# A change to a kernel

A Trainium2 kernel in raw Bass. Each change is traced through the code before it is run; then its result is given, and at the end why.

## The inputs

From the reference program:

~~~python
D_MODEL = 1024
BATCH = 1
SEQ = 256
DEPTH = 2
GRID_W = 64
CTX_LEN = 256
N_MIXERS = 2
EPS = 1e-6
MLA_HEADS = 16
Q_LORA = 512
KV_LORA = 256
QK_NOPE = 64
QK_ROPE = 32
V_HEAD = 64
ROPE_THETA = 10000.0
Q_BLOCK = 128
SSD_EXPAND = 2
SSD_INNER = SSD_EXPAND * D_MODEL
SSD_HEADDIM = 64
SSD_HEADS = SSD_INNER // SSD_HEADDIM
SSD_GROUPS = 4
SSD_STATE = 128
SSD_CONV = 5
SSD_CONV_DIM = SSD_INNER + 2 * SSD_GROUPS * SSD_STATE
SSD_IN_DIM = SSD_INNER + SSD_CONV_DIM + 2 * SSD_HEADS
CHUNK = 128
FFN_HIDDEN = ((8 * D_MODEL // 3 + 255) // 256) * 256
kernel_name = "hybrid_mla_ssd_diffusion_block"
_drawn_inputs = setup_inputs
def setup_inputs(seed: int = 0) -> dict:
    key = jax.random.key(seed)
    ks = jax.random.split(key, 32)
    NA = (DEPTH + 1) // 2
    NB = DEPTH // 2
    f32 = jnp.float32
    nrm = lambda k, shape, s: jax.random.normal(k, shape, f32) * s
    gain = lambda k, shape: 1.0 + 0.02 * jax.random.normal(k, shape, f32)
    dt0 = jnp.exp(jax.random.uniform(ks[22], (NB, 2, SSD_HEADS), f32, math.log(1e-3), math.log(1e-1)))
    return {
        "x": nrm(ks[0], (BATCH, SEQ, D_MODEL), 1.0),
        "c": nrm(ks[1], (BATCH, D_MODEL), 1.0),
        "ctx": nrm(ks[2], (BATCH, CTX_LEN, D_MODEL), 1.0),
        "c_ctx": nrm(ks[3], (D_MODEL,), 1.0),
        "ada_w": nrm(ks[4], (DEPTH, D_MODEL, 6 * D_MODEL), D_MODEL ** -0.5),
        "ada_b": nrm(ks[5], (DEPTH, 6 * D_MODEL), 0.02),
        "norm_mix": gain(ks[6], (DEPTH, D_MODEL)),
        "norm_ffn": gain(ks[7], (DEPTH, D_MODEL)),
        "ffn_w1": nrm(ks[8], (DEPTH, D_MODEL, FFN_HIDDEN), D_MODEL ** -0.5),
        "ffn_w3": nrm(ks[9], (DEPTH, D_MODEL, FFN_HIDDEN), D_MODEL ** -0.5),
        "ffn_w2": nrm(ks[10], (DEPTH, FFN_HIDDEN, D_MODEL), FFN_HIDDEN ** -0.5),
        "mla_w_in": nrm(ks[11], (NA, D_MODEL, Q_LORA + KV_LORA + QK_ROPE), D_MODEL ** -0.5),
        "mla_q_norm": gain(ks[12], (NA, Q_LORA)),
        "mla_w_uq": nrm(ks[13], (NA, Q_LORA, MLA_HEADS * (QK_NOPE + QK_ROPE)), Q_LORA ** -0.5),
        "mla_kv_norm": gain(ks[14], (NA, KV_LORA)),
        "mla_w_ukv": nrm(ks[15], (NA, KV_LORA, MLA_HEADS * (QK_NOPE + V_HEAD)), KV_LORA ** -0.5),
        "mla_w_o": nrm(ks[16], (NA, MLA_HEADS * V_HEAD, D_MODEL), (MLA_HEADS * V_HEAD) ** -0.5),
        "ssd_w_in": nrm(ks[17], (NB, D_MODEL, SSD_IN_DIM), D_MODEL ** -0.5),
        "ssd_conv_w": nrm(ks[18], (NB, SSD_CONV, SSD_CONV_DIM), SSD_CONV ** -0.5),
        "ssd_conv_b": nrm(ks[19], (NB, SSD_CONV_DIM), 0.02),
        "ssd_dt_bias": dt0 + jnp.log(-jnp.expm1(-dt0)),
        "ssd_a_log": jnp.log(jax.random.uniform(ks[20], (NB, 2, SSD_HEADS), f32, 1.0, 16.0)),
        "ssd_d": gain(ks[21], (NB, SSD_HEADS)),
        "ssd_norm": gain(ks[23], (NB, SSD_INNER)),
        "ssd_w_o": nrm(ks[24], (NB, SSD_INNER, D_MODEL), SSD_INNER ** -0.5),
        "final_norm": gain(ks[25], (D_MODEL,)),
    }
def setup_inputs(seed=0):
    import zlib
    import numpy as np
    out = dict(_drawn_inputs(seed))
    spreads = {}
    factors = {'norm_mix': 4.543,
     'norm_ffn': 2.882,
     'mla_q_norm': 8.0,
     'mla_kv_norm': 8.0,
     'ssd_conv_b': 25.156,
     'ssd_d': 64.0,
     'ssd_norm': 36.174,
     'final_norm': 8.308}
    for name, (base, spread) in spreads.items():
        noise = np.random.default_rng([zlib.crc32(name.encode()), seed]).standard_normal(out[name].shape)
        drawn = base * np.exp(spread * noise) if base else spread * noise
        out[name] = __import__('jax').numpy.asarray(drawn.astype(out[name].dtype))
    for name, factor in factors.items():
        out[name] = (out[name] * factor).astype(out[name].dtype)
    return out
~~~

## The kernel

This version passes the check below. Parts that the changes do not touch are left out, as marked.

~~~python
import numpy as np
D = 1024
CTX = 256
LAT = 256
TOK = CTX + LAT
KD = D // 128
HEADS = 16
ROPE = 32
QKD = 96
KQ = 512 // 128
KKV = 256 // 128
HID = 2816
KH = HID // 128
# ... lines 14 to 17 left out
INNER = 2048
KI = INNER // 128
EPS = 1e-6
GRID_W = 64
PAR = {}
# ... lines 23 to 40 left out
SO = ZS + 16
F1 = SO + 2 * KD
# ... lines 43 to 50 left out
RING = 4
# ... lines 52 to 68 left out
NORM_K = [8, 2, 4, 8, 8, 0, 8, 8]
SPLIT = {3: (5, 6, 7), 4: (7,)}
NB = [sum(k for v, k in enumerate(NORM_K[:w]) if v not in SPLIT and v != 2) for w in range(len(NORM_K) + 1)]
DONE = [len([v for v in range(w) if v not in SPLIT]) for w in range(len(NORM_K) + 1)]
# ... lines 73 to 82 left out
ADD1, ADD2, ADD3, ADD4 = 11, 20, 28, 36
# ... lines 84 to 90 left out
def program(nc, a, out):
# ... lines 92 to 96 left out
    MUL, ADD, SUB = ALU.mult, ALU.add, ALU.subtract
    ds = bass.ds
    with ExitStack() as fixed:
        def sb(name, shape, dt=f32, stack=fixed):
            return stack.enter_context(nc.sbuf_tensor(name, shape, dt))
        def sem(name):
            return fixed.enter_context(nc.semaphore(name))
        X = sb("residual", [128, KD, TOK])
        raw = [sb(f"raw{i}", [128, 1024]) for i in range(RING)]
        wh = [sb(f"w_hi{i}", [128, 1024], f32r) for i in range(RING)]
        wl = [sb(f"w_lo{i}", [128, 1024], f32r) for i in range(RING)]
        T = sb("scratch", [128, 8, 512])
# ... lines 109 to 115 left out
        mod = [sb(f"mod{i}", [128, 48, 2]) for i in range(2)]
        gain = [sb(f"gain{i}", [128, 8, 2]) for i in range(4)]
        crow = sb("silu_c_rows", [128, 2, 1024])
        eps_q = sb("eps_q", [128, 1])
        bank = [fixed.enter_context(nc.psum_tensor(f"bank{i}", [128, 512], f32)) for i in range(8)]
# ... lines 121 to 124 left out
        with ExitStack() as ph:
            Hmh, Hml = (sb(f"mla_h_{p}", [128, KD, TOK], f32r, ph) for p in ("hi", "lo"))
# ... lines 127 to 131 left out
            cnh, cnl = (sb(f"c_normed_{p}", [128, KQ + KKV, TOK], f32r, ph) for p in ("hi", "lo"))
# ... lines 133 to 136 left out
            q_root, q_scale, q_neg = (sb(f"q_{p}", [128, 4], f32, ph) for p in ("root", "scale", "neg"))
            probs = sb("probs", [128, 3, 512], f32, ph)
            P2, rtmp = (T[:, 5:8, :], probs), T[:, 4, 0:LAT]
            PT = sb("probs_t", [128, 6, 256], f32, ph)
            mx, nm, ssum, rs_ = (sb(f"softmax_{p}", [128, 4], f32, ph) for p in ("max", "negmax", "sum", "inv"))
            def halves(O, j, u, r):
                return O[64 * u:64 * u + 64, ds(j, 1), :].rearrange("p o (s h t) -> p (o s) h t", s=2, h=2)[:, :, r, :]
        with ExitStack() as ph:
            H0h, H0l = (sb(f"ffn0_h_{p}", [128, KD, TOK], f32r, ph) for p in ("hi", "lo"))
            U0h, U0l = (sb(f"ffn0_hidden_{p}", [128, KH, TOK], f32r, ph) for p in ("hi", "lo"))
            vec_w = [T[:, 4 + 2 * r:6 + 2 * r, :].rearrange("p a n -> p (a n)") for r in range(2)]
            vec_prod = sb("matvec_products", [128, 1024], f32, ph)
        with ExitStack() as ph:
            et = misc
            cbf, cbb = X[:, :, 0:128], X[:, :, 128:256]
            with ExitStack() as ph2:
                H1h, H1l = (sb(f"ssd_h_{p}", [128, KD, TOK], f32r, ph2) for p in ("hi", "lo"))
# ... lines 154 to 157 left out
            with ExitStack() as ph2:
                hf = sb("h_space", [128, 2 * KD, TOK], f32, ph2)
                xs2 = sb("xs", [128, 3, GW], f32, ph2)
                hst = sb("state", [128, 2, 2, GW], f32, ph2)
            with ExitStack() as ph2:
                Hyh, Hyl = (sb(f"y_{p}", [128, KI, LAT], f32r, ph2) for p in ("hi", "lo"))
            sb("ssd_space", [128, 12304], f32, ph)
            with ExitStack() as ph2:
                ysplit = sb("y_split", [128, 4, INNER], f32r, ph2)
            xtok = sb("x_tok", [128, 4, INNER], f32, ph)
            Bt = sb("B_tok", [128, 4, GROUPS, 128], f32, ph)
            CT = sb("C_T", [128, GROUPS, LAT], f32, ph)
            zs = sb("z_gate", [128, KI, LAT], f32, ph)
            dt = sb("dt", [128, 4, 64], f32, ph)
            dtA = sb("dtA", [128, 4, 64], f32, ph)
            w6 = sb("state_w", [128, 6, SH], f32, ph)
            E = sb("decay", [128, GH, 128], f32, ph)
            Y = sb("y_tok", [128, 4, GW], f32, ph)
            def squared(g):
                return crow[:, 0 if g == 0 else 1, :]
            def hyh(k):
                at = GW * (k // 4) + LAT * (k % 2)
                return ysplit[:, k % 4 // 2, at:at + LAT]
            def hyl(k):
                at = GW * (k // 4) + LAT * (k % 2)
                return ysplit[:, 2 + k % 4 // 2, at:at + LAT]
            xsf = (T[:, 0, :], T[:, 1, :], tab[:, TAB["cos"]:NTAB], xs2[:, 0, :], xs2[:, 1, :], xs2[:, 2, :])
            def mask_at(d_):
                return hf[:, 0:KD, 128 * d_:128 * d_ + 128]
# ... lines 187 to 195 stand in the diff
        ones_set, silu_c = sem("ones_set"), sem("silu_c_done")
        ada_first = [sem(f"ada_first{i}") for i in range(ADA0 // 2)]
        ada_used = sem("ada_used")
        crow_in, crow_silu, vec_used, vec_out, vec_bias = (sem(x) for x in ("crow_in", "crow_silu", "vec_used", "vec_out", "vec_bias"))
        vec_in = [sem(f"vec_in{i}") for i in range(2)]
        row_cp, row_tr, mod_ev, mod_done = sem("row_copied"), sem("row_turned"), sem("mod_out"), sem("mod_done")
        sq_ready, sq_used, root, inv = sem("sq_ready"), sem("sq_used"), sem("rms_root"), sem("rms_inv")
        x_sq, gate_sq, gate_acc, sum_done = (sem(x) for x in ("x_squared", "gate_squared", "gate_summed", "sum_done"))
        nx, nodd = sem("over_rms"), sem("normed_odd")
        nv, nhi, nlo = sem("normed"), sem("normed_hi"), sem("normed_lo")
        proj_out = sem("proj_out")
        kr_part, kr_done = sem("kr_part"), sem("kr_done")
        q_nope, q_raw, q_ctx, q_perm, rope_part, q_rope = (sem(x) for x in ("q_nope", "q_raw", "q_ctx", "q_swapped", "rope_part", "q_roped"))
        cq_lo, kr_cp, q_rcp = sem("cq_lo"), sem("kr_copied"), sem("q_rcp")
        k_mm, k_out, v_out, v_mm = sem("k_mm"), sem("k_out"), sem("v_out"), sem("v_mm")
        dt_cp, dt_tr = sem("dt_copied"), sem("dt_turned")
        s_mm, maxed, nmax, exp_done, rcp, p_norm = (sem(x) for x in ("scores_mm", "maxed", "negmax", "exp_done", "sum_inv", "p_norm"))
        pt_mm, pt_out, o_mm, o_hi, o_lo = (sem(x) for x in ("pt_mm", "pt_out", "o_mm", "o_hi_", "o_lo_"))
        added, half_out = sem("added"), sem("half_out")
        h_sq, h_sum, h_root, h_inv, h_nv, h_nx, h_odd, h_hi, h_lo = (sem(x) for x in (
            "half_squared", "half_summed", "half_root", "half_inv", "half_normed", "half_over_rms", "half_odd", "half_hi", "half_lo"))
        silu_done, hid_f, hid_hi, hid_lo = (sem(x) for x in ("silu_done", "hid_f", "hid_hi", "hid_lo"))
        up_zero, conv_up, conv_init, conv_tap, conv_y, conv_tr, conv_ev, bt_cp = (sem(x) for x in (
            "up_zero", "conv_up", "conv_init", "conv_tap", "conv_y", "conv_tr", "conv_ev", "bt_copied"))
        dt_dve, dt_act, cum_mm, cum_exp = (sem(x) for x in ("dt_dve", "dt_act", "cum_mm", "cum_exp"))
        w6_done = sem("state_w_done")
        cb_mm, cb_done = sem("cb_mm"), sem("cb_done")
        xs_f, st_mm = sem("xs_f"), sem("states_mm")
        st_cp, st_dec, st_sum, off_mm = (sem(x) for x in ("st_copied", "st_dec", "st_sum", "off_mm"))
        mk_f, mk_b, dec_mm, dec_exp, gb, gd, wf = (sem(x) for x in (
# ... lines 226 to 231 stand in the diff
        out_done, stored = sem("out_done"), sem("stored")
        block = fixed.enter_context(nc.Block())
        @block.sync
        def _(sp):
            def load(n, s, dst_cols, src):
                if late(n, RING):
                    sp.wait_ge(w_lo, n - RING + 1)
                sp.dma_start(raw[s % RING][:, 0:dst_cols], src).then_inc(raw_loaded[s % RING], 16)
            def one(name, t):
                return a[name][ds(t, 1), :, :].rearrange("o p n -> (o p) n")
# ... lines 242 to 251 left out
            sp.dma_start(X[:, :, :], a["xT"]).then_inc(x_in, 16)
# ... lines 253 to 337 left out
            sp.wait_ge(stored, 16 * KD)
        @block.gpsimd
        def _(pool):
# ... lines 341 to 344 left out
            def accumulate(w, n):
                b = SQ[w]
                pool.wait_ge(sum_done, DONE[w])
                for k in range(1, pooled(w)):
# ... lines 349 to 352 left out
                    nc.gpsimd.tensor_tensor(T[:, ACC[w], 0:n], before, T[:, (b + k) % 2, 0:n], ADD).then_inc(sq_used, 2 if k == 1 else 1)
            def over_rms(w, src, c0, c1):
                pool.wait_ge(inv, DONE[w] + 1)
                for k in range(1, NORM_K[w], 2):
                    if k >= 5:
                        pool.wait_ge(nlo, NB[w] + k - 3)
                    nc.gpsimd.tensor_tensor(T[:, 6 + k // 2 % 2, 0:c1 - c0], src(k), T[:, 5, 0:c1 - c0], MUL).then_inc(nx, 1)
            def over_rms_half(w):
                for h, (_, c0, c1) in enumerate(HALF):
                    b = 2 * (w - 3) + h
                    pool.wait_ge(h_inv, b + 1)
                    for k in range(1, KD, 2):
                        if k >= 5:
                            pool.wait_ge(h_lo, 8 * b + k - 3)
                        nc.gpsimd.tensor_tensor(T[:, 6 + k // 2 % 2, c0:c1], X[:, k, c0:c1], T[:, 5, c0:c1], MUL).then_inc(h_nx, 1)
# ... lines 368 to 382 left out
            pool.wait_ge(hid_lo, KH)
            accumulate(4, TOK)
            over_rms_half(4)
            pool.wait_ge(added, ADD2)
            pool.wait_ge(w_used, BC)
# ... lines 388 to 424 left out
            def add_skip(m):
# ... lines 426 to 429 left out
                nc.gpsimd.tensor_tensor(y, y, T[:, 7, :], ADD).then_inc(yx, 1)
            pool.wait_ge(w_used, ZS)
# ... lines 432 to 444 left out
            for m in range(8):
                skip_x(m)
                if m < 5:
                    weigh_x(m + 3)
                add_skip(m)
                if m < 5:
                    backward(m + 3)
                    mask_forward(m + 3)
                if m in (5, 7):
                    pool.wait_ge(gate_sq, 2 if m == 5 else 3)
                    if m == 7:
                        pool.wait_ge(gate_acc, 1)
                    nc.gpsimd.tensor_tensor(squared(0), squared(0), squared(1), ADD).then_inc(gate_acc, 1)
            accumulate(6, LAT)
            over_rms(6, lambda k: X[:, k, CTX:TOK], CTX, TOK)
            accumulate(7, LAT)
        @block.scalar
        def _(act):
            A = nc.scalar.activation
            def hi(n, s):
                if isinstance(n, int) and n >= NBLK:
                    return
                act.wait_ge(raw_loaded[s % RING], 4 * (n - s % RING) + 16)
                if late(n, RING):
                    act.wait_ge(w_used, n - RING + 1)
                c = COLS[s]
                A(wh[s % RING][:, 0:c], raw[s % RING][:, 0:c], ACT.Copy).then_inc(w_hi, 1)
            def square(w, k, src):
# ... lines 473 to 475 left out
                else:
                    act.wait_ge(sum_done, DONE[w])
                A(T[:, m % 2, 0:src.shape[-1]], src, ACT.Square).then_inc(sq_ready, 1)
            def squares(w, m, q0, c0):
                act.wait_ge(added, q0 + m + 1)
                square(w, m, X[:, m, c0:TOK])
            def rms(w, n, dim):
                act.wait_ge(sum_done, DONE[w] + 1)
                if w >= 1:
                    act.wait_ge(inv, DONE[w])
                A(T[:, 4, 0:n], bank[NORM_BANK[w]][:, 0:n], ACT.Sqrt, bias=eps[:, 0:1], scale=1.0 / dim).then_inc(root, 1)
            def sqrt_table(i):
                A(spare[:, i:i + 1], eps[:, 0:1], ACT.Sqrt)
            def square_half(w, i, m, h, count):
                act.wait_ge(added, count)
                _, c0, c1 = HALF[h]
                A(T[:, SQ_AT[w, m], c0:c1], X[:, m, c0:c1], ACT.Square).then_inc(h_sq, 1)
            def rms_half(w, h):
                _, c0, c1 = HALF[h]
                act.wait_ge(h_sum, 2 * (w - 3) + h + 1)
                A(T[:, 4, c0:c1], bank[6 + h][:, 0:256], ACT.Sqrt, bias=eps[:, 0:1], scale=1.0 / D).then_inc(h_root, 1)
            def his_half(w, h, ks, hdst, gn, shift):
                m, c0, c1 = HALF[h]
                b = 2 * (w - 3) + h
                for k in ks:
                    if k % 2 == 0:
                        act.wait_ge(h_nv, 4 * b + k // 2 + 1)
                        A(hdst[:, k, c0:c1], T[:, 2 + k // 2 % 2, c0:c1], ACT.Identity, bias=shift(k, m)).then_inc(h_hi, 1)
                    else:
                        act.wait_ge(h_nx, 4 * b + k // 2 + 1)
                        v = T[:, 6 + k // 2 % 2, c0:c1]
                        A(v, v, ACT.Identity, bias=shift(k, m), scale=gn(k, m)).then_inc(h_odd, 1)
                        act.wait_ge(h_odd, 4 * b + k // 2 + 1)
                        A(hdst[:, k, c0:c1], v, ACT.Copy).then_inc(h_hi, 1)
# ... lines 510 to 527 left out
            def his(w, groups, hdst, shift, ks=None):
                t0 = groups[0][1]
                for k in ks or range(NORM_K[w]):
                    act.wait_ge(nv, NB[w] + k + 1)
# ... lines 532 to 538 left out
            def his_shared(w, groups, hdst, gn, shift):
                t0, t1 = groups[0][1], groups[-1][2]
                for k in range(NORM_K[w]):
                    if k % 2 == 0:
                        act.wait_ge(nv, NB[w] + k + 2)
                        for m, c0, c1 in groups:
                            v = T[:, 2 + k // 2 % 2, c0 - t0:c1 - t0]
                            if shift is None:
                                ins = A(hdst(k, c0, c1), v, ACT.Copy)
                            else:
                                ins = A(hdst(k, c0, c1), v, ACT.Identity, bias=shift(k, m))
                    else:
                        act.wait_ge(nx, ODD[w] + k // 2 + 1)
                        for m, c0, c1 in groups:
                            v = T[:, 6 + k // 2 % 2, c0 - t0:c1 - t0]
                            if shift is None:
                                ins = A(v, v, ACT.Copy, scale=gn(k, m))
                            else:
                                ins = A(v, v, ACT.Identity, bias=shift(k, m), scale=gn(k, m))
                        ins.then_inc(nodd, 1)
                        act.wait_ge(nodd, ODD[w] + k // 2 + 1)
                        ins = A(hdst(k, t0, t1), T[:, 6 + k // 2 % 2, 0:t1 - t0], ACT.Copy)
                    ins.then_inc(nhi, 1)
            act.wait_ge(par_in, 16)
            act.wait_ge(ones_set, 1)
            A(scm[:, :, 0:2].rearrange("p k s -> p s k"), par[:, 0:16].rearrange("p (s k) -> p s k", s=2), ACT.Silu).then_inc(silu_c, 1)
# ... lines 565 to 567 left out
            for k in range(KD):
                A(T[:, k, :], X[:, k, :], ACT.Square).then_inc(x_sq, 1)
# ... lines 570 to 577 left out
            A(crow[:, :, :], crow[:, :, :], ACT.Silu).then_inc(crow_silu, 1)
            whole = [(0, 0, TOK)]
            for t in range(7):
                act.wait_ge(w_used, IN + t + 1)
                if t == 2:
                    A(kf[64:96, 0, :], bank[0][64:96, :], ACT.Copy).then_inc(proj_out, 1)
                elif t < 2:
                    square(1, t, bank[t % 2][:, :])
                    A(cq[:, t, :], bank[t % 2][:, :], ACT.Copy).then_inc(proj_out, 1)
                else:
                    k = t - 3
                    square(2, k, bank[t % 2][:, :])
                    A(cnh[:, KKV + k, :], bank[t % 2][:, :], ACT.Copy, scale=par[:, PAR["q_norm"] + k:PAR["q_norm"] + k + 1]).then_inc(proj_out, 1)
# ... lines 591 to 595 left out
                if t == 5:
                    for b in range(1, 4):
                        A(kf[64:96, b, :], kf[64:96, 0, :], ACT.Copy).then_inc(kr_cp, 1)
            for g in range(8):
                if g < 7:
                    act.wait_ge(v_mm, g + 1)
                else:
                    act.wait_ge(w_used, VB + 2)
                A(v[:, g // 2, 512 * (g % 2):512 * (g % 2) + 512], bank[2 + g % 4][:, :], ACT.Copy).then_inc(v_out, 1)
# ... lines 605 to 645 left out
            def exps(i, p):
# ... lines 647 to 656 left out
                else:
                    for t in range(2):
                        act.wait_ge(nmax, 4 * i + t + 3)
                        A(P[:, 2, 256 * t:256 * t + 256], bank[4][:, 256 * t:256 * t + 256], ACT.Exp,
                          bias=nm[:, 2 + t:3 + t], scale=q_scale[:, t:t + 1], accum_out=ssum[:, 2 + t:3 + t]).then_inc(exp_done, 1)
# ... lines 662 to 703 left out
            def hidden(j, g, u, nt, U, n, s):
                act.wait_ge(w_used, n + 1)
                if late(g, 2):
                    act.wait_ge(hid_f, g - 1)
                A(T[:, u, 0:nt], bank[2 + 2 * u][:, 0:nt], ACT.Silu).then_inc(silu_done, 1)
                hi(n + 4, s + 4)
                hi(n + 5, s + 5)
                act.wait_ge(hid_f, g + 1)
                A(U[:, ds(j, 1), :].rearrange("p o t -> p (o t)"), T[:, 2 + u, 0:nt], ACT.Copy).then_inc(hid_hi, 1)
# ... lines 713 to 725 left out
            def conv(t, n, s, u, kind):
                seg = slice(1, 2) if kind == "C" else slice(0, 2)
                o = bank[2 + t if kind == "B" and t >= 2 else u]
                act.wait_ge(w_used, n + 1)
                if late(t, 2):
                    act.wait_ge(conv_tap, 4 * t - 4)
                if kind == "C":
                    A(up[:, u, 1, 2:258], o[:, 256:512], ACT.Copy).then_inc(conv_up, 1)
                else:
                    A(up[:, u, :, 2:258], o[:, :].rearrange("p (s t) -> p s t", s=2), ACT.Copy).then_inc(conv_up, 1)
                act.wait_ge(conv_up, t + 1)
                acc = T[:, u, :].rearrange("p (s t) -> p s t", s=2)[:, seg, :]
                A(acc, up[:, u, seg, 0:256], ACT.Identity, bias=par[:, ds(PAR["conv_b"] + t, 1)],
                  scale=par[:, ds(PAR["conv_w"] + 5 * t, 1)]).then_inc(conv_init, 1)
# ... lines 740 to 745 left out
                if kind == "C":
                    A(CT[:, t - 4:t - 3, :], acc, ACT.Silu).then_inc(conv_y, 1)
                    return
                y = T[:, 2 + u, :].rearrange("p (s t) -> p s t", s=2)[:, seg, :]
                A(y, acc, ACT.Silu).then_inc(conv_y, 1)
                if kind == "B":
                    act.wait_ge(conv_y, t + 1)
                    A(BT[:, t, :], T[:, 2 + u, 256:512], ACT.Copy).then_inc(bt_cp, 1)
            for t in range(8):
                conv(t, BC + t, BC + t, t % 2, "BC"[t // 4])
            act.wait_ge(w_used, DT + 1)
            A(dtT[:, :], bank[4][0:64, :], ACT.Copy).then_inc(dt_cp, 1)
# ... lines 758 to 761 left out
            A(V_[:, 2, :], V_[:, 1, :], ACT.Exp, scale=-1.0).then_inc(dt_act, 1)
# ... lines 763 to 773 left out
            def z_out(t):
                act.wait_ge(w_used, ZS + t + 1)
                A(zs[:, t, :], bank[z_bank(t)][:, 0:LAT], ACT.Copy).then_inc(z_cp, 1)
                hi(ZS + t + 4, ZS + t + 4)
            def z_silu(g):
                act.wait_ge(z_cp, 4 * g + 4)
                z = zs[:, 4 * g:4 * g + 4, :]
                A(z, z, ACT.Silu).then_inc(z_done, 1)
# ... lines 782 to 789 left out
            def start_state(e):
# ... lines 791 to 793 left out
                A(hst[:, e % 2, 0, :], bank[0][:, :], ACT.Copy).then_inc(st_cp, 1)
# ... lines 795 to 805 left out
            def gated_his(g):
                act.wait_ge(yt_done, 2 * g + 2)
                act.wait_ge(xs_f, 6 * g + 6)
                for k in range(4 * g, 4 * g + 4):
                    A(hyh(k), zs[:, k, :], ACT.Copy, scale=par[:, PAR["ssd_norm"] + k:PAR["ssd_norm"] + k + 1]).then_inc(hy_hi, 1)
# ... lines 811 to 823 left out
            for m in range(8):
# ... lines 825 to 833 left out
                else:
                    hi(SO + 2 * m - 8, SO + 2 * m - 8)
                    hi(SO + 2 * m - 7, SO + 2 * m - 7)
                if m < 5:
                    mask_backward(m + 3)
                if m in (1, 3, 5):
                    z_silu((m + 1) // 2)
            sqrt_table(3)
            gated_his(3)
            square_gated(3)
# ... lines 844 to 850 stand in the diff
                    n = SO + 12 + (1, 2, 4, 5).index(m)
                    hi(n, n)
                if m == 6:
                    hi(SO + 16, SO + 16)
# ... lines 855 to 867 stand in the diff
                    hi(G1 + 3 * m + r + RING, G1 + 3 * m + r + RING)
                squares(7, m, ADD3, CTX)
            rms(7, LAT, D)
        @block.vector
        def _(dve):
            V = nc.vector
            def lo(n, s):
                if isinstance(n, int) and n >= NBLK:
                    return
                dve.wait_ge(w_hi, n + 1)
                c = COLS[s]
                V.tensor_tensor(wl[s % RING][:, 0:c], raw[s % RING][:, 0:c], wh[s % RING][:, 0:c].bitcast(f32), SUB).then_inc(w_lo, 1)
            def inverse_root(w, n):
                dve.wait_ge(root, DONE[w] + 1)
                V.reciprocal(T[:, 5, 0:n], T[:, 4, 0:n]).then_inc(inv, 1)
            def norm(w, src, nk, groups, gn, hdst, ldst, shift, between=lambda k: None):
                b = NB[w]
                t0, t1 = groups[0][1], groups[-1][2]
                if w:
                    inverse_root(w, t1 - t0)
                dve.wait_ge(inv, DONE[w] + 1)
                shared = w in SHARED
                slot = (lambda k: 2 + k // 2 % 2) if shared else (lambda k: 2 + k % 2)
                def value(k):
                    if k >= (4 if shared else 2):
                        dve.wait_ge(nlo, b + k - (3 if shared else 1))
                    for m, c0, c1 in groups:
                        ins = V.scalar_tensor_tensor(T[:, slot(k), c0 - t0:c1 - t0], src(k, c0, c1), gn(k, m),
                                                     T[:, 5, c0 - t0:c1 - t0], MUL, MUL)
                    ins.then_inc(nv, 2 if shared else 1)
                def low(k):
                    dve.wait_ge(nhi, b + k + 1)
                    if shared and k % 2:
                        V.tensor_tensor(ldst(k, t0, t1), T[:, 6 + k // 2 % 2, 0:t1 - t0], hdst(k, t0, t1).bitcast(f32), SUB).then_inc(nlo, 1)
                        return
                    for m, c0, c1 in groups:
                        v, h = T[:, slot(k), c0 - t0:c1 - t0], hdst(k, c0, c1).bitcast(f32)
                        if shift is None:
                            ins = V.tensor_tensor(ldst(k, c0, c1), v, h, SUB)
                        else:
                            ins = V.scalar_tensor_tensor(ldst(k, c0, c1), v, shift(k, m), h, ADD, SUB)
                    ins.then_inc(nlo, 1)
                if shared:
                    value(0)
                    for k in range(0, nk, 2):
                        if k + 2 < nk:
                            value(k + 2)
                        low(k)
                        low(k + 1)
                    return
                between(-1)
                value(0)
                for k in range(1, nk):
                    between(k - 1)
                    value(k)
                    low(k - 1)
                between(nk - 1)
                low(nk - 1)
# ... lines 926 to 930 left out
            def ada_out(g, layer, it):
                dve.wait_ge(row_tr, g + 1)
                V.tensor_tensor(mod[layer][:, ds(4 * it, 4), :], bank[7][:, 256:384].rearrange("p (m c) -> p m c", c=32)[:, :, 0:2],
                                par[:, ds(PAR["ada_b"] + 48 * layer + 4 * it, 4)].unsqueeze(2).to_broadcast([128, 4, 2]), ADD).then_inc(mod_ev, 1)
# ... lines 935 to 943 left out
            def bias(layer, t0, t1, vectors):
                dve.wait_ge(vec_used, vectors)
                ab = par[:, PAR["ada_b"] + 48 * layer + t0:PAR["ada_b"] + 48 * layer + t1]
                V.tensor_tensor(mod[layer][:, t0:t1, :], mod[layer][:, t0:t1, :],
                                ab.unsqueeze(2).to_broadcast([128, t1 - t0, 2]), ADD).then_inc(vec_bias, 1)
            def gains(which, layer, chunk, name, ready, groups, k):
                dve.wait_ge(ready, groups)
                g = par[:, PAR[name] + 8 * layer:PAR[name] + 8 * layer + 8]
                V.scalar_tensor_tensor(gain[which][:, :, :], mod[layer][:, 8 * chunk:8 * chunk + 8, :], 1.0,
                                       g.unsqueeze(2).to_broadcast([128, 8, 2]), ADD, MUL).then_inc(mod_done, 1)
# ... lines 954 to 972 left out
            for t in range(7):
                if t >= 3:
                    k = t - 3
                    dve.wait_ge(proj_out, t + 1)
                    V.scalar_tensor_tensor(cnl[:, KKV + k, :], bank[t % 2][:, :], par[:, PAR["q_norm"] + k:PAR["q_norm"] + k + 1],
                                           cnh[:, KKV + k, :].bitcast(f32), MUL, SUB).then_inc(cq_lo, 1)
                lo(IN + t + RING, IN + t + RING)
                if t == 2:
                    dve.wait_ge(inputs_in, 32)
                    dve.wait_ge(proj_out, 3)
                    V.tensor_tensor(rtmp[64:96, :], bank[0][96:128, CTX:TOK], tab[96:128, TAB["sin"]:TAB["sin"] + LAT], MUL).then_inc(kr_part, 1)
                    V.tensor_tensor(kf[64:96, 0, CTX:TOK], kf[64:96, 0, CTX:TOK], tab[64:96, TAB["cos"]:TAB["cos"] + LAT], MUL).then_inc(kr_part, 1)
                    dve.wait_ge(kr_part, 2)
                    V.tensor_tensor(kf[64:96, 0, CTX:TOK], kf[64:96, 0, CTX:TOK], rtmp[64:96, :], ADD).then_inc(kr_done, 1)
# ... lines 987 to 994 left out
            for v in range(len(VEC_IN), VEC_HEADS):
                if v == VEC_HEADS - 1:
                    dve.wait_ge(root, DONE[2] + 1)
                    V.reciprocal(q_scale[:, :], q_root[:, :]).then_inc(inv, 1)
                    dve.wait_ge(inv, DONE[2] + 1)
# ... lines 1000 to 1004 left out
            def rotate(g, b):
# ... lines 1006 to 1009 left out
                V.tensor_tensor(rope_c[:, :], qr[:, CTX:TOK], tabv("cos", LAT), MUL).then_inc(rope_part, 1)
# ... lines 1011 to 1149 left out
            def hidden(j, g, u, nt, Uh, Ul, n, s):
                lo(n + 4, s + 4)
                dve.wait_ge(w_used, n + 2)
                dve.wait_ge(silu_done, g + 1)
                if late(g, 2):
                    dve.wait_ge(hid_lo, g - 1)
                V.tensor_tensor(T[:, 2 + u, 0:nt], bank[3 + 2 * u][:, 0:nt], T[:, u, 0:nt], MUL).then_inc(hid_f, 1)
                lo(n + 5, s + 5)
                dve.wait_ge(hid_hi, g + 1)
                V.tensor_tensor(Ul[:, ds(j, 1), :].rearrange("p o t -> p (o t)"), T[:, 2 + u, 0:nt],
                                Uh[:, ds(j, 1), :].rearrange("p o t -> p (o t)").bitcast(f32), SUB).then_inc(hid_lo, 1)
# ... lines 1161 to 1216 left out
            V.tensor_scalar(V_[:, 3, :], V_[:, 2, :], 1.0, None, ADD).then_inc(dt_dve, 1)
            dve.wait_ge(dt_dve, 3)
            V.tensor_scalar(V_[:, 5, :], V_[:, 3, :], -1.0, None, ADD).then_inc(dt_dve, 1)
# ... lines 1220 to 1222 left out
            V.tensor_tensor(V_[:, 5, :], V_[:, 5, :], V_[:, 1, :], ADD).then_inc(dt_dve, 1)
# ... lines 1224 to 1226 left out
            V.tensor_tensor(V_[:, 4, :], V_[:, 4, :], V_[:, 1, :], ADD).then_inc(dt_dve, 1)
# ... lines 1228 to 1234 left out
            V.scalar_tensor_tensor(dt[:, :, :].rearrange("p t h -> p (t h)"), V_[:, 0, :], 0.0, V_[:, 4, :], ALU.max, ADD).then_inc(dt_dve, 1)
# ... lines 1236 to 1259 left out
            def states(e):
# ... lines 1261 to 1270 left out
                V.tensor_tensor(hst[:, e % 2, 1, :], T[:, 6, :], bank[1][:, :], ADD).then_inc(st_sum, 1)
            def carried(e):
                g, d_ = divmod(e, 2)
                for z in range(2):
# ... lines 1275 to 1282 left out
                    else:
# ... lines 1284 to 1288 left out
                        V.tensor_tensor(y, y, T[:, 6, :], ADD).then_inc(y_off, 1)
# ... lines 1290 to 1305 left out
            def add_diagonal(m):
# ... lines 1307 to 1310 left out
                V.tensor_tensor(y, y, bank[4][:, :], ADD).then_inc(y_done, 1)
# ... lines 1312 to 1317 left out
            def gated_los(g):
                for k in range(4 * g, 4 * g + 4):
                    dve.wait_ge(hy_hi, k + 1)
                    V.scalar_tensor_tensor(hyl(k), zs[:, k, :], par[:, PAR["ssd_norm"] + k:PAR["ssd_norm"] + k + 1],
                                           hyh(k).bitcast(f32), MUL, SUB).then_inc(hy_lo, 1)
            def scale_add(m):
                dve.wait_ge(w_used, SO + (5 + m if m < 4 else 2 * m + 2))
                V.tensor_tensor(T[:, 2 + m % 2, 0:LAT], bank[SO_BANK[m]][:, 0:LAT], T[:, 5, 0:LAT], MUL).then_inc(so_scaled, 1)
                dve.wait_ge(so_scaled, m + 1)
                V.scalar_tensor_tensor(X[:, m, CTX:TOK], T[:, 2 + m % 2, 0:LAT], mod[1][:, 16 + m, 0:1],
                                       X[:, m, CTX:TOK], MUL, ADD).then_inc(added, 1)
# ... lines 1329 to 1347 left out
                lo(ZS + 7 + 2 * m, ZS + 7 + 2 * m)
                if m in (2, 4, 6):
                    gated_los(m // 2 - 1)
                gate(m)
                if m < 6:
                    carried(m + 2)
            lo(SO + 6, SO + 6)
            gated_los(3)
            for n in range(7, 12):
                lo(SO + n, SO + n)
# ... lines 1358 to 1365 stand in the diff
                    lo(SO + 16, SO + 16)
# ... lines 1367 to 1379 stand in the diff
                add(G1 + 3 * m + 3, m, m % 2, 1, 5, xlat)
                lo(G1 + 3 * m + 2 + RING, G1 + 3 * m + 2 + RING)
            dve.wait_ge(added, ADD4)
            dve.wait_ge(root, DONE[7] + 1)
            V.reciprocal(T[:, 5, 0:LAT], T[:, 4, 0:LAT]).then_inc(inv, 1)
            dve.wait_ge(inv, DONE[7] + 1)
            for k in range(KD):
                V.scalar_tensor_tensor(yout[:, k, :], X[:, k, CTX:TOK], par[:, PAR["final"] + k:PAR["final"] + k + 1],
                                       T[:, 5, 0:LAT], MUL, MUL).then_inc(out_done, 1)
        @block.tensor
        def _(pe):
            mm = nc.tensor.matmul
            def three(o, lh, ll, rh, rl, first, final):
                mm(o, lh, rl, start=first, stop=False)
                mm(o, lh, rh, start=False, stop=False)
                return mm(o, ll, rh, start=False, stop=final)
            def tile(n, s, o, h, l, k0, nk, first, final):
                pe.wait_ge(w_lo, n + 1)
                for k in range(nk):
                    w = slice(128 * k, 128 * k + 128)
                    last = three(o, wh[s % RING][:, w], wl[s % RING][:, w], h(k0 + k), l(k0 + k),
                                 first and k == 0, final and k == nk - 1)
                return last
            def pair(n, outs, h, l, nk, per, base):
                pe.wait_ge(w_lo, n + 2 * per)
                for k in range(nk):
                    pe.wait_ge(nlo, base + k + 1)
                    r, w = divmod(k, 8)
                    w = slice(128 * w, 128 * w + 128)
                    for i, o in enumerate(outs):
                        sl = (n + per * i + r) % RING
                        last = three(o, wh[sl][:, w], wl[sl][:, w], h(k), l(k), k == 0, k == nk - 1)
                        if k == nk - 1 and i == 0:
                            last.then_inc(w_used, per)
                last.then_inc(w_used, per)
# ... lines 1415 to 1435 left out
            def half_pair(w, n, outs, hh_, hl_, h):
                _, c0, c1 = HALF[h]
                pe.wait_ge(w_lo, n + 2)
                for k in range(KD):
                    pe.wait_ge(h_lo, 8 * (2 * (w - 3) + h) + k + 1)
                    ws = slice(128 * k, 128 * k + 128)
                    for i, o in enumerate(outs):
                        sl = (n + i) % RING
                        last = three(o[:, c0:c1], wh[sl][:, ws], wl[sl][:, ws], hh_[:, k, c0:c1], hl_[:, k, c0:c1], k == 0, k == KD - 1)
                        if h and k == KD - 1:
                            last.then_inc(w_used, 1)
            def four_halves(w, n, outs, hh_, hl_):
                half_pair(w, n, outs[0:2], hh_, hl_, 0)
                half_sum(w, 1)
                if w == 3:
                    pe.wait_ge(added, 10)
# ... lines 1452 to 1454 left out
            def norm_sum(w, n):
                b, K = SQ[w], NORM_K[w]
                pe.wait_ge(root, DONE[w])
                pe.wait_ge(sq_used, b + K - 1 - USED[w])
                mm(bank[NORM_BANK[w]][:, 0:n], ones[:, :], T[:, ACC[w], 0:n], start=True, stop=False)
                pe.wait_ge(sq_ready, b + K)
                mm(bank[NORM_BANK[w]][:, 0:n], ones[:, :], T[:, (b + K - 1) % 2, 0:n], start=False, stop=True).then_inc(sum_done, 1)
# ... lines 1462 to 1483 left out
            for t in range(1, 7):
# ... lines 1485 to 1492 left out
                if t >= 2:
                    tile(IN + t, IN + t, bank[t % 2][:, :], lambda k: Hmh[:, k, :], lambda k: Hml[:, k, :], 0, 8,
                         True, True).then_inc(w_used, 1)
# ... lines 1496 to 1501 left out
            pe.wait_ge(w_lo, VB + 2)
            pe.wait_ge(nlo, NB[2])
            for g in range(8):
# ... lines 1505 to 1507 left out
                for k in range(KKV):
                    sl = (VB + k) % RING
                    last = three(bank[2 + g % 4][:, :], cnh[:, k, tk], cnl[:, k, tk], wh[sl][:, c], wl[sl][:, c], k == 0, k == KKV - 1)
                    if g == 7:
                        last.then_inc(w_used, 1)
                if g < 7:
                    last.then_inc(v_mm, 1)
                if g == 0:
                    b = SQ[2]
                    pe.wait_ge(root, DONE[2])
# ... lines 1518 to 1653 left out
            def ffn(j, g, u, nt, h, l, n, s, kwait):
                if kwait is not None:
                    for b, count in ((silu_done, g - 1), (hid_f, g - 1)):
                        if g >= 2:
                            pe.wait_ge(b, count)
                    pair(n, (bank[2 + 2 * u][:, 0:nt], bank[3 + 2 * u][:, 0:nt]), h, l, KD, 1, kwait)
                    return
                if late(g, 2):
                    pe.wait_ge(silu_done, g - 1)
                tile(n, s, bank[2 + 2 * u][:, 0:nt], h, l, 0, 8, True, True).then_inc(w_used, 1)
                if late(g, 2):
                    pe.wait_ge(hid_f, g - 1)
                tile(n + 1, s + 1, bank[3 + 2 * u][:, 0:nt], h, l, 0, 8, True, True).then_inc(w_used, 1)
# ... lines 1667 to 1714 left out
            last.then_inc(w_used, 1)
# ... lines 1716 to 1748 left out
            def z_tile(t):
                if t >= 2:
                    pe.wait_ge(z_cp, t - 1 if t < 4 else t)
                tile(ZS + t, ZS + t, bank[z_bank(t)][:, 0:LAT], lambda k: H1h[:, k, CTX:TOK],
                     lambda k: H1l[:, k, CTX:TOK], 0, 8, True, True).then_inc(w_used, 1)
# ... lines 1754 to 1800 left out
            def out_part(n, m, w0, k0, nk, first, final):
                pe.wait_ge(w_lo, SO + n + 1)
                sl = (SO + n) % RING
                for k in range(nk):
                    pe.wait_ge(hy_lo, k0 + k + 1)
                    w = slice(128 * (w0 + k), 128 * (w0 + k) + 128)
                    last = three(bank[SO_BANK[m]][:, 0:LAT], wh[sl][:, w], wl[sl][:, w], hyh(k0 + k), hyl(k0 + k),
                                 first and k == 0, final and k == nk - 1)
                if w0 + nk == 8:
                    last.then_inc(w_used, 1)
            def out_tile(n):
                m, r = SO_ORDER[n]
                if r == 0:
                    ready = {0: (st_sum, 8), 1: (st_sum, 8), 2: (off_rd, 16), 3: (off_rd, 16), 4: (z_cp, 16),
                             5: (dec_exp, 16), 6: (yt_done, 8), 7: (added, ADD2 + 1)}[m]
# ... lines 1816 to 1846 left out
                    out_part(4 + m, m, w0, 8 + w0, 4, False, final)
            pe.wait_ge(dec_exp, 16)
            pe.wait_ge(root, DONE[5])
            pe.wait_ge(gate_acc, 2)
            for g in (0, 3):
                if g:
                    pe.wait_ge(gate_sq, GROUPS)
                for f in range(4):
                    last = mm(bank[6][:, 0:LAT], ones[:, :], squared(g)[:, 256 * f:256 * f + 256],
                              start=g + f == 0, stop=g + f == 6)
# ... lines 1857 to 1869 stand in the diff
            norm_sum(7, LAT)
def tiles(w, cols=128):
    k, m = w.shape
    return np.ascontiguousarray(w.reshape(k // 128, 128, m // cols, cols).transpose(2, 1, 0, 3).reshape(m // cols, 128, -1))
def columns(v):
    return v.reshape(-1, 128).T
def swap_halves():
    return np.concatenate([np.arange(8, 16), np.arange(0, 8), np.arange(24, 32), np.arange(16, 24)])
def shape_tables():
    i = np.arange(128)
# ... lines 1880 to 1884 left out
    inv = (10000.0 ** (-np.arange(8, dtype=np.float32) * 2.0 / 16)).astype(np.float32)
    for axis, pos in ((0, tok // GRID_W), (1, tok % GRID_W)):
        ang = (pos.astype(np.float32)[None, :] * inv[:, None]).astype(np.float32)
# ... lines 1888 to 1894 left out
def lay_out(i):
    o = {}
    o["xT"] = np.concatenate([i["ctx"][0], i["x"][0]], axis=0).T.reshape(KD, 128, TOK).transpose(1, 0, 2)
# ... lines 1898 to 1947 left out
~~~

## The check

Each version is built for the chip and then run in the instruction-level simulator with its race detector on. The run must end, and the outputs must be finite and agree with the reference within bounds. A version can fail by a data race, a semaphore race, a deadlock, NaN or inf, wrong values, a read of memory that it has not written, or a refusal by the build. The simulator fills memory that was never written with NaN and refuses most reads of bytes that still belong to an earlier tile. The race detector takes semaphore waits and drains, with what follows from them, as order. Queue order serves between TensorE's matmuls and transposes, except in the row-tile case below; on another engine it does not order a compute instruction's write after an earlier compute instruction's read, whatever the distance. It also counts as data races, when nothing orders them, two engines on one PSUM bank and 32-partition quadrant, reads included; two matmuls from different row tiles of one tiling mode into one bank and quadrant; and two Pool instructions in which different Q7 cores both read or both write the same 16 partitions, the cores being counted from each operand's start partition. A wait on an engine's compute instruction covers its earlier compute instructions. Most reads of SBUF or PSUM bytes last written under another tensor's name are refused, padding included.

## Change 1, to the kernel above

~~~diff
--- before.py
+++ after.py
@@ -187,9 +187,10 @@
             def weights_at(u):
                 return hf[:, KD:2 * KD, 128 * u:128 * u + 128]
         with ExitStack() as ph:
-            H2h, H2l = (sb(f"ffn1_h_{p}", [128, KD, LAT], f32r, ph) for p in ("hi", "lo"))
+            H2h, H2l = (sb(f"ffn1_h_{p}", [128, KD, LAT + 2], f32r, ph) for p in ("hi", "lo"))
             U1h, U1l = (sb(f"ffn1_hidden_{p}", [128, KH, LAT], f32r, ph) for p in ("hi", "lo"))
             yout = sb("y_out", [128, KD, LAT], f32, ph)
+            shift_out = sb("shift_out", [128, 2, 2], f32, ph)
         raw_loaded = [sem(f"raw_loaded{i}") for i in range(RING)]
         w_hi, w_lo, w_used = sem("w_hi"), sem("w_lo"), sem("w_used")
         par_in, x_in, inputs_in = sem("par_in"), sem("x_in"), sem("inputs_in")
@@ -226,6 +227,7 @@
             "masked_forward", "masked_backward", "dec_mm", "dec_exp", "g_backward", "g_done", "w_f32"))
         z_cp, z_done = sem("z_copied"), sem("z_done")
         hy_hi, hy_lo, so_scaled = sem("gated_hi"), sem("gated_lo"), sem("out_scaled")
+        h2_hi, h2_lo, f1_scaled, f3_scaled = sem("gained_hi"), sem("gained_lo"), sem("first_scaled"), sem("third_scaled")
         off_rd, y_off = sem("off_read"), sem("y_off_done")
         dg_mm, dx, yx, y_done, yt_mm, yt_done = (sem(x) for x in (
             "diag_mm", "dx", "y_dx", "y_done", "yt_mm", "yt_done"))
@@ -844,7 +846,12 @@
             for n in range(8, 12):
                 hi(SO + n, SO + n)
             rms(5, LAT, INNER)
-            xlat = [(0, CTX, TOK)]
+            act.wait_ge(hy_lo, KI)
+            A(H2h[:, :, LAT:LAT + 2], mod[1][:, 24:32, :], ACT.Copy).then_inc(h2_hi, 1)
+            def gained_hi(m):
+                act.wait_ge(added, ADD2 + m + 1)
+                A(H2h[:, m, 0:LAT], X[:, m, CTX:TOK], ACT.Copy, scale=gain[3][:, m, 0:1]).then_inc(h2_hi, 1)
+            gained_hi(0)
             squares(6, 0, ADD2, CTX)
             for m in range(1, 8):
                 if m in (1, 2, 4, 5):
@@ -855,13 +862,21 @@
                     hi(SO + 17, SO + 17)
                 if m == 7:
                     hi(SO + 18, SO + 18)
+                gained_hi(m)
                 squares(6, m, ADD2, CTX)
             hi(SO + 19, SO + 19)
             rms(6, LAT, D)
-            his_shared(6, xlat, lambda k, c0, c1: H2h[:, k, :], lambda k, m: gain[3][:, k, m:m + 1], lambda k, m: mod[1][:, 24 + k, m:m + 1])
+            def hidden_scaled(j, g, u, n, s):
+                act.wait_ge(f1_scaled, 2 * j + 2)
+                act.wait_ge(hid_f, g - 1)
+                A(T[:, u, 0:LAT], T[:, 6 + u, 0:LAT], ACT.Silu, bias=shift_out[:, u, 0:1]).then_inc(silu_done, 1)
+                hi(n + 4, s + 4)
+                hi(n + 5, s + 5)
+                act.wait_ge(hid_f, g + 1)
+                A(U1h[:, ds(j, 1), :].rearrange("p o t -> p (o t)"), T[:, 2 + u, 0:LAT], ACT.Copy).then_inc(hid_hi, 1)
             with act.Fori(0, KH // 2) as i:
                 for u in range(2):
-                    hidden(2 * i + u, KH + 2 * i + u, u, LAT, U1h, F1 + 4 * i + 2 * u, F1 + 2 * u)
+                    hidden_scaled(2 * i + u, KH + 2 * i + u, u, F1 + 4 * i + 2 * u, F1 + 2 * u)
             sqrt_table(4)
             for m in range(8):
                 for r in range(3):
@@ -1358,8 +1373,16 @@
             inverse_root(5, LAT)
             dve.wait_ge(inv, DONE[5] + 1)
             xlat = [(0, CTX, TOK)]
+            dve.wait_ge(h2_hi, 1)
+            V.tensor_tensor(H2l[:, :, LAT:LAT + 2], mod[1][:, 24:32, :], H2h[:, :, LAT:LAT + 2].bitcast(f32), SUB).then_inc(h2_lo, 1)
+            def gained_lo(m):
+                dve.wait_ge(h2_hi, m + 2)
+                V.scalar_tensor_tensor(H2l[:, m, 0:LAT], X[:, m, CTX:TOK], gain[3][:, m, 0:1], H2h[:, m, 0:LAT].bitcast(f32),
+                                       MUL, SUB).then_inc(h2_lo, 1)
             for m in range(8):
                 scale_add(m)
+                if m:
+                    gained_lo(m - 1)
                 if m in (1, 2, 3, 4):
                     lo(SO + 11 + m, SO + 11 + m)
                 if m == 5:
@@ -1367,13 +1390,30 @@
                     lo(SO + 17, SO + 17)
                 if m == 6:
                     lo(SO + 18, SO + 18)
+            gained_lo(7)
             lo(SO + 19, SO + 19)
-            dve.wait_ge(added, ADD3)
-            norm(6, lambda k, c0, c1: X[:, k, c0:c1], 8, xlat, lambda k, m: gain[3][:, k, m:m + 1],
-                 lambda k, c0, c1: H2h[:, k, :], lambda k, c0, c1: H2l[:, k, :], lambda k, m: mod[1][:, 24 + k, m:m + 1])
+            inverse_root(6, LAT)
+            dve.wait_ge(inv, DONE[6] + 1)
+            def hidden_scaled(j, g, u, n, s):
+                lo(n + 4, s + 4)
+                dve.wait_ge(w_used, n + 1)
+                dve.wait_ge(silu_done, g - 1)
+                V.tensor_tensor(T[:, 6 + u, 0:LAT], bank[2 + 2 * u][:, 0:LAT], T[:, 5, 0:LAT], MUL).then_inc(f1_scaled, 1)
+                V.tensor_copy(shift_out[:, u, 0:1], bank[2 + 2 * u][:, LAT:LAT + 1]).then_inc(f1_scaled, 1)
+                dve.wait_ge(w_used, n + 2)
+                dve.wait_ge(hid_lo, g - 1)
+                V.tensor_tensor(T[:, 2 + u, 0:LAT], bank[3 + 2 * u][:, 0:LAT], T[:, 5, 0:LAT], MUL).then_inc(f3_scaled, 1)
+                V.tensor_copy(shift_out[:, u, 1:2], bank[3 + 2 * u][:, LAT:LAT + 1]).then_inc(f3_scaled, 1)
+                lo(n + 5, s + 5)
+                dve.wait_ge(f3_scaled, 2 * j + 2)
+                dve.wait_ge(silu_done, g + 1)
+                V.scalar_tensor_tensor(T[:, 2 + u, 0:LAT], T[:, 2 + u, 0:LAT], shift_out[:, u, 1:2], T[:, u, 0:LAT], ADD, MUL).then_inc(hid_f, 1)
+                dve.wait_ge(hid_hi, g + 1)
+                V.tensor_tensor(U1l[:, ds(j, 1), :].rearrange("p o t -> p (o t)"), T[:, 2 + u, 0:LAT],
+                                U1h[:, ds(j, 1), :].rearrange("p o t -> p (o t)").bitcast(f32), SUB).then_inc(hid_lo, 1)
             with dve.Fori(0, KH // 2) as i:
                 for u in range(2):
-                    hidden(2 * i + u, KH + 2 * i + u, u, LAT, U1h, U1l, F1 + 4 * i + 2 * u, F1 + 2 * u)
+                    hidden_scaled(2 * i + u, KH + 2 * i + u, u, F1 + 4 * i + 2 * u, F1 + 2 * u)
             for m in range(8):
                 lo(G1 + 3 * m + RING, G1 + 3 * m + RING)
                 lo(G1 + 3 * m + 1 + RING, G1 + 3 * m + 1 + RING)
@@ -1857,13 +1897,25 @@
             last.then_inc(sum_done, 1)
             for n in range(8, 16):
                 out_tile(n)
-            norm_sum(6, LAT)
-            h2 = (lambda k: H2h[:, k, :]), (lambda k: H2l[:, k, :])
+            def gained_tile(n, s, o, first):
+                pe.wait_ge(w_lo, n + 1)
+                for k in range(KD):
+                    if first:
+                        pe.wait_ge(h2_lo, k + 2)
+                    w = slice(128 * k, 128 * k + 128)
+                    last = three(o[:, 0:LAT + 2], wh[s % RING][:, w], wl[s % RING][:, w], H2h[:, k, :], H2l[:, k, :], k == 0, k == KD - 1)
+                last.then_inc(w_used, 1)
             for j in range(2):
-                ffn(j, KH + j, j, LAT, *h2, F1 + 2 * j, F1 + 2 * j, NB[6] if j == 0 else None)
+                gained_tile(F1 + 2 * j, F1 + 2 * j, bank[2 + 2 * j], j == 0)
+                if j == 0:
+                    norm_sum(6, LAT)
+                gained_tile(F1 + 2 * j + 1, F1 + 2 * j + 1, bank[3 + 2 * j], False)
             with pe.Fori(1, KH // 2) as i:
                 for u in range(2):
-                    ffn(2 * i + u, KH + 2 * i + u, u, LAT, *h2, F1 + 4 * i + 2 * u, F1 + 2 * u, None)
+                    pe.wait_ge(f1_scaled, 4 * i + 2 * u - 2)
+                    gained_tile(F1 + 4 * i + 2 * u, F1 + 2 * u, bank[2 + 2 * u], False)
+                    pe.wait_ge(f3_scaled, 4 * i + 2 * u - 2)
+                    gained_tile(F1 + 4 * i + 2 * u + 1, F1 + 2 * u + 1, bank[3 + 2 * u], False)
             pe.wait_ge(hid_lo, 2 * KH)
             for m in range(8):
                 w2(ADD3, m, G1 + 3 * m, LAT, lambda k: U1h[:, k, :], lambda k: U1l[:, k, :])
~~~

### Trace

1. The hunks, in order.
 - Allocation: `H2h, H2l` widen to `[128, 8, 258]` f32r. `shift_out` `[128, 2, 2]` is added after `yout`.
 - Semaphores: `h2_hi, h2_lo, f1_scaled, f3_scaled` are new.
 - Scalar: a shift copy into H2h columns 256:258 and `gained_hi(m)` from X are added. `his_shared(6, ...)` goes, and with it its waits on `nv` and `nx` and its `nhi` and `nodd` increments. `hidden_scaled` reads T[6+u] and writes T[u].
 - Vector: the shift residue, `gained_lo(m)` and `inverse_root(6)` are added. `norm(6, ...)` goes, and with it its `nv` and `nlo` increments. `hidden_scaled` writes T[6+u], T[2+u] and shift_out.
 - Tensor: `gained_tile` into banks 2 to 5 replaces `ffn`, and `norm_sum(6)` moves behind the first gained tile.
 - Pool: no hunk. The offsets of the third hunk (844 to 846, from one line added twice before it) confirm that nothing between lines 231 and 844 changes.

2. Where do the new H2 bytes lie? H2h takes 8*258*4 = 8256 bytes from the phase base and H2l ends at 16512. `h_space` covers 0 to 32768 there, and `ssd_space` pushes `ysplit` to 49216 to 81984. So the early writes of H2 miss `ysplit`, which the output projection is still reading. The old readers of `h_space` are the decay and the diagonal matmuls. They precede `y_done` and `yt_done`, and `gated_his(3)` waits `yt_done` 8. H1, at the same base, is last read by `z_tile(15)`, covered by `z_cp` 16 in `z_silu(3)`. `act.wait_ge(hy_lo, KI)` follows both.

3. Is every byte of H2 written before PE reads it? PE reads `H2h[:, k, :]`, all 258 columns. Columns 256:258 come from the shift copy (h2_hi 1) and the subtraction (h2_lo 1). Columns 0:256 of row k come with h2_hi k+2 and h2_lo k+2. `pe.wait_ge(h2_lo, k + 2)` gives 2 for k = 0 and 9 for k = 7, and nine increments exist. The output is 258 fp32 = 1032 bytes, inside one 2 KiB bank.

4. Is the arithmetic sound? W(gain·x·r + shift) equals r·W(gain·x) + W·shift, with r constant over partitions in T[5]. Column 256 is the latent column of `mod[1][:, 24:32, :]`, and `shift_out[:, u, 0:1]` and `1:2` take it for the two weights. Scalar applies Silu with that bias; Vector does (T[2+u] + shift)·T[u]. The values agree.

5. Are the operands legal? Pointer scalars are `[128, 1]`, each Vector instruction takes at most one tensor from PSUM, and `three` keeps its f32r operands. `shift_out` sits at 69760, inside the old `ysplit`; its first write follows `w_used` F1+1, which follows all output-projection matmuls on PE's queue.

6. The counts of the new loop. At j = 0, u = 0: f1_scaled goes to 2, and Scalar waits `2 * j + 2` = 2. At j = 1 the wait is 4. At j = 21 it is 44, and 22 trips of two increments give 44. PE at i = 1, u = 0 waits f1_scaled 2, the release of bank 2 by j = 0; at i = 10, u = 1 it waits 40, which is two tiles back (j = 19). These hold. T[6+u] is rewritten at g after `silu_done` g-1, so Scalar's read two tiles earlier is finished.

7. Which removed increments does something still wait for? Pool's printed tail still has `accumulate(6, LAT)`, then `over_rms(6, lambda k: X[:, k, CTX:TOK], CTX, TOK)`, then `accumulate(7, LAT)`. Does `over_rms(6)` still run? It waits `inv` DONE[6]+1, which the retained `inverse_root(6, LAT)` supplies. So it starts: k = 1 writes `T[:, 6, 0:256]` and k = 3 writes `T[:, 7, 0:256]`, with no other wait.

8. What else touches T[6] and T[7] then? Vector's new `V.tensor_tensor(T[:, 6 + u, 0:LAT], bank[2 + 2 * u]..., MUL)` writes the same bytes. Before its first trip Vector waits `inv`, `w_used` F1+1 and an old `silu_done` count. Pool's products signal only `nx`, and the one reader of `nx` for w = 6 was `his_shared`, now removed. So neither write is ordered against the other. Scalar's Silu read of T[6+u] is equally unordered against Pool's writes. The first F1 tile is issued before `norm_sum(6)`, so Vector reaches T[6] soon after `inv`, close to Pool's k = 1 write. The overview page of the Trainium skill says engines run in parallel and synchronize only through semaphores. This is a write-write race on SBUF.

9. Does Pool get further? At k = 5 it waits `nlo` NB[6] + 2. NB[6] = 8 + 2 + 0 = 10, so 12. The only printed increments for w = 6 were in the removed `norm(6)`, and norm 7 on Vector writes `yout` without touching `nlo`. Pool therefore stays there, `accumulate(7)` never signals `sq_used`, and `norm_sum(7)` on PE cannot pass. A hang follows, but only at the final norm, after the whole second feed-forward has run over the raced slots.

10. Another place: PE starts bank 2 once h2_lo is 2, that is after `scale_add(1)` on Vector. `scale_add(2)` to `scale_add(7)` may still have to read their banks. Previously `nlo` from norm 6 stood behind all eight additions. If SO_BANK for a later m is 2, PE overwrites an output not yet added. SO_BANK is left out, so this stays a possibility, and it too would be a race.

11. Weighing. The leftover Pool `over_rms(6)` writes T[6] and T[7] unordered with Vector's scaled products on every schedule, as soon as the inverse root is ready. The missing `nlo` increments would hang the program later. The forecast is a data race on the scratch tile as the first failure, with the deadlock behind it.

Verdict before the run: it fails with a data race (chance of passing: 3 in 100).

### Result

The version deadlocked.

~~~text
DeadlockException: Deadlock detected!
simulate(): machine quiescent with 8 timeline(s) still parked — deadlock:
  Core 0: DVE waits for ACT, ACT waits for DVE.
  The program has branches, so an instruction said to be still to come may never run.
  Core 0: DVE is stuck at I-4973 (TensorTensor, kernel.py:894): w_hi (Sem104) is 162 and must be >= 163. ACT I-2755 (Activation, kernel.py:473) would add 1, but comes 5 instructions after I-2740, where ACT is stuck; 23 more instructions would add to it.
  Core 0: ACT is stuck at I-2740 (RegisterAlu, just before kernel.py:872): first_scaled (Sem224) is 0 and must be >= 2. DVE I-4982 (TensorTensor, kernel.py:1401) would add 1, but comes 3 instructions after I-4973, where DVE is stuck; 3 more instructions would add to it.
  Core 0: PL is stuck at I-1016 (TensorTensor, kernel.py:361): normed_lo (Sem144) is 10 and must be >= 12. Everything found on this core that adds to it has run; DVE I-2999 (TensorTensor, kernel.py:921) is the last in program order.
  Core 0: PE is stuck at I-9867 (RegisterAlu, just before kernel.py:1433): first_scaled (Sem224) is 0 and must be >= 2. DVE I-4982 (TensorTensor, kernel.py:1401) would add 1, but comes 3 instructions after I-4973, where DVE is stuck; 3 more instructions would add to it.
  Core 0: SP is stuck at I-10587 (FusedRegOps, just before kernel.py:241): w_lo (Sem105) is 162 and must be >= 163. DVE I-4973 (TensorTensor, kernel.py:894) would add 1, but DVE is stuck at i
~~~

## Trying a fix

DVE is stuck in `lo(n + 4, s + 4)`, with `w_hi` 162 of 163. The missing increment is ACT's `hi(n + 4, s + 4)`, which change 1 left behind `act.wait_ge(f1_scaled, 2 * j + 2)`. At j = 0 that wait needs 2 and sees 0, because both `f1_scaled` increments stand after the stuck `lo` on DVE: a cycle. The old Silu waited only for PE. PE and SP wait behind DVE. PL is separate: `normed_lo` is 10 of 12, as step 9 found, and step 8's race on T[6] and T[7] belongs to the same leftover `over_rms(6)`. A repair can give `w_hi` before ACT waits for the product, and drop the Pool call whose products nothing reads. Moving `hi` forward keeps DVE's order; its own wait, `w_used` n+1, rests on PE alone.

~~~diff
--- before.py
+++ after.py
@@ -459,5 +459,4 @@
                     nc.gpsimd.tensor_tensor(squared(0), squared(0), squared(1), ADD).then_inc(gate_acc, 1)
             accumulate(6, LAT)
-            over_rms(6, lambda k: X[:, k, CTX:TOK], CTX, TOK)
             accumulate(7, LAT)
         @block.scalar
@@ -868,8 +867,8 @@
             rms(6, LAT, D)
             def hidden_scaled(j, g, u, n, s):
+                hi(n + 4, s + 4)
                 act.wait_ge(f1_scaled, 2 * j + 2)
                 act.wait_ge(hid_f, g - 1)
                 A(T[:, u, 0:LAT], T[:, 6 + u, 0:LAT], ACT.Silu, bias=shift_out[:, u, 0:1]).then_inc(silu_done, 1)
-                hi(n + 4, s + 4)
                 hi(n + 5, s + 5)
                 act.wait_ge(hid_f, g + 1)
~~~

ACT now raises `w_hi` before it needs `f1_scaled`, so DVE passes `lo` and forms the product; `hi(n + 5)` needs only PE's next tile. Pool goes straight to `accumulate(7)`, and in the new loop T[6] and T[7] are left to DVE and ACT. No semaphore total changes except `nx`, which has no later reader in print. What remains is the left-out `SO_BANK`: `w_lo` for F1 comes after `scale_add(5)`, so only outputs 6 and 7 could clash with bank 2 or 3. Chance of passing: 85 in 100.

The patched version passed the check.

The run confirms that the two edits together give an order that ends with right values; neither was run alone, and the patched version was not run on a chip. The patch cures both stops and keeps the change. Scalar's Silu now also stands behind `raw_loaded`. By the code, moving Vector's `lo(n + 4, s + 4)` below the `f1_scaled` increments would break the cycle too, with the Pool call still dropped; that was not run.

"The old Silu waited only for PE" is false: it also had `act.wait_ge(hid_f, g - 1)`. "Rests on PE alone" omits `raw_loaded` in `hi`, and so does "`hi(n + 5)` needs only PE's next tile". "Bank 2 or 3" is false: bank 3 follows `h2_lo` 9. Whether output 6 or 7 lies in bank 2 rests on the left-out `SO_BANK`, so the `SO_BANK` remark is a guess.

## Why change 1 failed

The deciding rule comes from the code: each queue stops at its first unmet wait, so an increment below that wait cannot help. Before the change Scalar's Silu read PSUM and needed no product of Vector's current trip. For Pool, a wait whose producer is removed must go with it or be given another producer. A chip would hang too; the Trainium skill's page on debugging hangs names unsatisfiable semaphore waits as a cause.

The trace in hindsight. Step 6 went wrong. It matched `f1_scaled` totals with the waits ("Scalar waits `2 * j + 2` = 2") and wrote "These hold". The counts agree, but it assumed that Vector reaches its increments, and never placed `lo(n + 4, s + 4)` and `hi(n + 4, s + 4)` in the two queues.

Step 8's "Vector reaches T[6] soon after `inv`" is therefore false: Vector parks at `lo` first, so its write to T[6 + u] never ran. The missing order with Pool is real in the code, but no run shows that race. Step 9 was right that Pool stops at `nlo`. Its "only at the final norm" is false, since the run stops in the first trip. Step 11's forecast of a race "on every schedule" and "as the first failure" is false for the same reason.

Step 10's "PE starts bank 2 once h2_lo is 2" leaves out `pe.wait_ge(w_lo, n + 1)`: for F1 that count follows `scale_add(5)`. The patched version keeps this code, and it passed.

To carry over. When one engine comes to wait for another's product, write both queues in order for the first trip and check that no wait stands before an increment that the wait's own producer needs first. Waits for prefetched weights count too. For a removed block, look on every engine for waits on the counters it raised.
